# A change to a kernel

A Trainium2 kernel in raw Bass. Each change is traced through the code before it is run; then its result is given, and at the end why.

## The inputs

From the reference program:

~~~python
D_MODEL = 1024
BATCH = 1
SEQ = 1024
DEPTH = 2
DEC_BATCH = 1
DEC_SEQ = 32
PAST_LEN = 1024
CHUNK = 64
Q_BLOCK = 128
HEAD_DIM = 64
FOX_HEADS = 6
FOX_W = FOX_HEADS * HEAD_DIM
SWA_HEADS = 6
SWA_KV_HEADS = 2
SWA_GROUP = SWA_HEADS // SWA_KV_HEADS
SWA_W = SWA_HEADS * HEAD_DIM
SWA_KV_W = SWA_KV_HEADS * HEAD_DIM
WINDOW = 128
WINDOW_CHUNKS = WINDOW // CHUNK
MLA_HEADS = 4
MLA_Q_LORA = 256
MLA_KV_LORA = 128
MLA_NOPE = 64
MLA_ROPE = 32
MLA_V = 64
MLA_QK = MLA_NOPE + MLA_ROPE
MLA_W = MLA_HEADS * MLA_V
ROPE_BASE = 10000.0
MIX_W = FOX_W + SWA_W + MLA_W
D_FF = 2816
CONV_W = 3
EPS = 1e-6
NEG_INF = -1e30
IN_SIZES = (FOX_W, FOX_W, FOX_W, FOX_HEADS, SWA_W, SWA_KV_W, SWA_KV_W, MLA_Q_LORA, MLA_KV_LORA, MLA_ROPE)
IN_W = sum(IN_SIZES)
IN_CUTS = tuple(int(c) for c in np.cumsum(IN_SIZES)[:-1])
kernel_name = 'hybrid_fox_swa_mla_convffn_stream_step'
~~~

The reference program's inputs, by name, type and shape:

~~~text
x_prompt: float32 [1, 1024, 1024]
x_sample: float32 [1, 32, 1024]
cache_fox_k: float32 [2, 1, 1024, 6, 64]
cache_fox_v: float32 [2, 1, 1024, 6, 64]
cache_fox_logf: float32 [2, 1, 1024, 6]
cache_swa_k: float32 [2, 1, 128, 2, 64]
cache_swa_v: float32 [2, 1, 128, 2, 64]
cache_mla_ckv: float32 [2, 1, 1024, 128]
cache_mla_krope: float32 [2, 1, 1024, 32]
state_ffn_conv: float32 [2, 1, 2, 2816]
g_norm1: float32 [2, 1024]
w_in: float32 [2, 1024, 2214]
b_fox_f: float32 [2, 6]
g_fox_q: float32 [2, 64]
g_fox_k: float32 [2, 64]
g_swa_q: float32 [2, 64]
g_swa_k: float32 [2, 64]
swa_sinks: float32 [2, 6]
g_mla_cq: float32 [2, 256]
g_mla_ckv: float32 [2, 128]
w_mla_uq: float32 [2, 256, 384]
w_mla_ukv: float32 [2, 128, 512]
g_mla_q: float32 [2, 96]
g_mla_k: float32 [2, 96]
g_mix_out: float32 [2, 1024]
w_out: float32 [2, 1024, 1024]
g_norm2: float32 [2, 1024]
w_ffn_up: float32 [2, 1024, 5632]
w_ffn_conv: float32 [2, 3, 2816]
b_ffn_conv: float32 [2, 2816]
w_ffn_down: float32 [2, 2816, 1024]
~~~

## The kernel

This version passes the check below. Parts that the changes do not touch are left out, as marked.

~~~python
import math
from contextlib import ExitStack, contextmanager
import numpy as np
import concourse.bass as bass
from concourse import mybir
F32 = mybir.dt.float32
F32R = mybir.dt.float32r
ACT = mybir.ActivationFunctionType
ALU = mybir.AluOpType
AX = mybir.AxisListType.X
P = 128
D = 1024
# ... lines 13 to 15 left out
DEPTH = 2
# ... lines 17 to 19 left out
TT = QT + 1
# ... lines 21 to 28 left out
DFF = 2816
FC = DFF // P
CW = 3
# ... lines 32 to 36 left out
IN_W = 2214
WN = 246
WSTEPS = IN_W // WN
V_G1, V_G2, V_GM, V_CW, V_CB, V_ST = 0, 8, 16, 24, 24 + CW * FC, 24 + (CW + 1) * FC
V_N = V_ST + 2 * FC
# ... lines 42 to 45 left out
class Steps:
    def __init__(self, eng, sem, base=0):
        self.eng, self.sem, self.base, self.n = eng, sem, base, 0
# ... lines 49 to 52 left out
    def wait(self, n):
        self.eng.wait_ge(self.sem, self.base + n)
    def after(self, ins):
        self.wait(self.mark(ins))
def is_first(i):
    return isinstance(i, int) and i == 0
# ... lines 59 to 62 left out
C_ID, C_TRI, C_ONE, C_MFOX, C_MMLA, C_COS = 0, 128, 256, 384, 512, 640
# ... lines 64 to 103 left out
class Places:
# ... lines 105 to 110 left out
    WHI, WLO = 83776, 83776 + 24576
    SLOT = 8192
# ... lines 113 to 116 left out
    def at(self, name, shape, offset, dt=F32):
        return self.nc.alloc_sbuf_tensor_at(name, shape, dt, offset=self.base + offset, align_bytes=8)
FEATS = lambda k, l: [(V_G1, k.g_norm1[l].rearrange("(c p) -> c p", p=P)),
# ... lines 120 to 123 left out
class Rows:
    def __init__(self, k, lay):
        self.k, self.lay = k, lay
        sem = k.sems["vec"]
# ... lines 128 to 131 left out
    def load(self, sp):
        k, lay = self.k, self.lay
        for at, src in self.free:
            sp.dma_start(k.row[:, at:at + src.shape[1]], src[lay].partition_broadcast(P)).then_inc(self.rows_in, 16)
# ... lines 136 to 138 left out
        for at, n, d in ((R_FQ, HD, HD), (R_SQ, HD, HD), (R_MQ, MQK, MQK)):
            last = dve.tensor_scalar(row[:, at:at + n], row[:, at:at + n], float(d) ** -0.5, None, ALU.mult)
        last.then_inc(self.scaled, 1)
        dve.wait_ge(self.scaled, 1)
        mq = row[:, R_MQ:R_MQ + MQK]
        dve.tensor_tensor(mq, mq, row[:, R_MK:R_MK + MQK], ALU.mult).then_inc(self.scaled, 1)
class Load:
    def __init__(self, nc, k, places, bank):
        self.k, self.bank = k, bank
        sem = k.sems["tok"]
        (self.const_in, self.feats_in, self.vec_turned, self.vec_ready, self.tile_moved, self.turned, self.staged,
         self.gained, self.hi_done, self.lo_done, self.summed, self.rooted, self.inverted,
         self.cleared) = (sem[n] for n in ("const", "feat", "vt", "vr", "x", "t", "st", "g", "hi", "lo", "ss", "rt",
                                           "iv", "clr"))
        row = places.ROW_OF_PROJ
        self.xin = [places.at(f"xin{t}", [P, D], t * row) for t in range(TT)]
# ... lines 155 to 173 stand in the diff
        sp.dma_start(self.xin[t][0:n, :], src).then_inc(self.tile_moved[t], 16)
    def store(self, sp):
        for t in range(TT):
            n = self.rows(t)
            sp.wait_ge(self.staged, t + 1)
            sp.dma_start(self.k.x_dram[:, :, t * P:t * P + n], self.stage[t][:, :, :])\
                .then_inc(self.tile_moved[t], 16)
# ... lines 181 to 195 stand in the diff
        if t >= 2:
            pe.wait_ge(self.gained, t - 1)
            pe.wait_ge(self.staged, t - 1)
        for c in range(DC):
            last = pe.transpose(self.tile(t)[:, c, :], self.xin[t][0:n, c * P:(c + 1) * P], ident[0:n, 0:n])
        last.then_inc(self.turned, 1)
    def scalar_first(self, act):
        k = self.k
        act.wait_ge(self.const_in, 16)
# ... lines 205 to 226 stand in the diff
    def vector_first(self, dve):
        dve.memset(self.k.rs1[:, :], 1.0).then_inc(self.cleared, 1)
        dve.wait_ge(self.vec_ready, 1)
    def vector(self, dve, t):
        n, k = self.rows(t), self.k
        at = slice(t * P, t * P + n)
# ... lines 233 to 248 stand in the diff
    def scale_ready(self, act, t):
        act.wait_ge(self.inverted, t + 1)
        act.wait_ge(self.tile_moved[t], 32)
def norm(nc, k, xT, hi, lo, vec, gain, tag, groups, also):
    with ExitStack() as s:
        G, HC = len(groups), DC // 2
        T = lambda n, shape: s.enter_context(nc.sbuf_tensor(n + tag, shape, F32))
        sq, hf, rs = T("nsq", [P, 2, DC, TN]), T("nhf", [P, 2, DC, TN]), T("nrs", [P, 2, G, TN])
        ps = s.enter_context(nc.psum_tensor("nps" + tag, [P, 2, G, 512], F32))
        sem = k.sems["norm"]
        squared, pool_squared, summed, logged, inverted, normed, hi_done, low, pool_low = (sem[n] for n in
                                                         ("sq", "ps", "sum", "ln", "rs", "hf", "hi", "lo", "lp"))
        ones = k.const[:, C_ONE:C_ONE + P]
        group_of = [g for g, (a, b) in enumerate(groups) for c in range(a, b)]
        cols = lambda t: slice(t * TN, (t + 1) * TN)
        half = lambda h: slice(h * HC, (h + 1) * HC)
        shared = HC + HC // 2
        with nc.Block() as block:
# ... lines 267 to 270 left out
            def _(act):
                def square(t):
                    if t >= 2:
                        act.wait_ge(summed, t - 1)
                    act.activation(sq[:, t % 2, half(0)], xT[:, half(0), cols(t)], ACT.Square).then_inc(squared, 1)
                def inverse_root(t):
# ... lines 277 to 279 left out
                    for g, (a, b) in enumerate(groups):
                        act.activation(rs[:, t % 2, g, :], ps[:, t % 2, g, 0:TN], ACT.Ln, scale=1.0 / (P * (b - a)),
                                       bias=k.const[:, C_EPS:C_EPS + 1]).then_inc(logged, 1)
# ... lines 283 to 287 left out
                for t in range(NT):
# ... lines 289 to 292 left out
                    for h in range(2):
                        act.wait_ge(normed, DC * t + HC * (h + 1))
                        act.activation(hi[:, half(h), cols(t)], hf[:, t % 2, half(h)], ACT.Copy).then_inc(hi_done, 1)
# ... lines 296 to 308 left out
            def _(dve):
                def low_half(t):
                    dve.wait_ge(hi_done, 2 * t + 1)
                    dve.tensor_tensor(lo[:, half(0), cols(t)], hf[:, t % 2, half(0)],
                                      hi[:, half(0), cols(t)].bitcast(F32), ALU.subtract).then_inc(low, 1)
                for t in range(NT):
                    dve.wait_ge(inverted, t + 1)
                    if t >= 2:
                        dve.wait_ge(low, t - 1)
# ... lines 318 to 325 left out
                dve.wait_ge(hi_done, 2 * NT)
# ... lines 327 to 329 left out
            def _(pool):
# ... lines 331 to 338 left out
                for t in range(NT):
                    pool.wait_ge(hi_done, 2 * t + 2)
# ... lines 341 to 343 left out
                    pool.tensor_tensor(lo[:, own, cols(t)], hf[:, t % 2, own],
                                       hi[:, own, cols(t)].bitcast(F32), ALU.subtract).then_inc(pool_low, 1)
# ... lines 346 to 351 left out
class ProjectIn:
    NB = 3
    def __init__(self, nc, k, lay, places, bank, proj, beside, rows):
        self.k, self.lay, self.bank, self.proj, self.beside, self.rows = k, lay, bank, proj, beside, rows
        S = places.SLOT
# ... lines 357 to 359 left out
        self.wlo = [places.at(f"wlo{tag}{b}", [P, DC, WN], places.WLO + b * S, F32R) for b in range(2)]
        sem = k.sems["win"]
        self.raw_in, self.hi_done, self.lo_done, self.tile_done, self.tile_free = (
            sem[n] for n in ("raw", "hi", "lo", "done", "tf"))
        self.per = TT // self.NB
    def steps(self, eng, body, first=0):
        for b in range(first, 2):
            body(0, b, b)
        with eng.Fori(1, WSTEPS // 2) as i:
            for b in range(2):
                body(i, b, 2 * i + b)
        body(WSTEPS // 2, 0, WSTEPS - 1)
    def columns_ready(self, eng, upto):
        for b in range(self.NB):
            eng.wait_ge(self.tile_free[b], self.per * w_in_steps(upto))
    def load_first(self, sp, b):
        sp.dma_start(self.raw[b][:, :, :], w_in_block(self.k, self.lay, b)).then_inc(self.raw_in[b], 16)
    def load(self, sp):
        def body(i, b, step):
            if is_first(i):
                return
            sp.wait_ge(self.lo_done[b], i)
            sp.dma_start(self.raw[b][:, :, :], w_in_block(self.k, self.lay, step)).then_inc(self.raw_in[b], 16)
        self.steps(sp, body)
        self.beside.load_store(sp, self.columns_ready)
    def low(self, pool, i, b):
        pool.wait_ge(self.hi_done[b], i + 1)
        if not (is_first(i) and b == 0):
            pool.wait_ge(self.lo_done[1 - b], i + b)
        pool.tensor_tensor(self.wlo[b][:, :, :], self.raw[b][:, :, :], self.whi[b][:, :, :].bitcast(F32), ALU.subtract)\
            .then_inc(self.lo_done[b], 1)
    def pool(self, pool, first):
        self.steps(pool, lambda i, b, step: self.low(pool, i, b), first)
    def split(self, act, step):
        i, b = divmod(step, 2)
        act.wait_ge(self.raw_in[b], 16 * i + 16)
        act.activation(self.whi[b][:, :, :], self.raw[b][:, :, :], ACT.Copy).then_inc(self.hi_done[b], 1)
# ... lines 397 to 413 stand in the diff
                self.beside.scalar_fox(act)
# ... lines 415 to 420 stand in the diff
                if is_first(step):
                    front.tensor_tile(pe, t)
                if not (is_first(step) and t < NB):
                    pe.wait_ge(self.tile_free[t % NB], step * per + t // NB)
                at = slice(t * P, t * P + n)
                for c in range(DC):
                    for m, (a, w) in enumerate(((k.hi, self.whi), (k.hi, self.wlo), (k.lo, self.whi))):
                        last = pe.matmul(bank[0:n, t % NB, 0:WN], a[:, c, at], w[b][:, c, :],
                                         start=(c == 0 and m == 0), stop=(c == DC - 1 and m == 2))
# ... lines 430 to 436 stand in the diff
        if t == 0:
# ... lines 438 to 449 stand in the diff
        prep.use(bank[:, 3:5, :])
        rows, ld = Rows(k, 0), Load(nc, k, places, bank)
        pin = ProjectIn(nc, k, 0, places, bank, proj, prep, rows)
        front = FrontOfFirst(ld)
        with nc.Block() as block:
# ... lines 455 to 477 stand in the diff
                ld.vector_first(dve)
                for t in range(TT):
                    ld.vector(dve, t)
                    if t:
                        ld.vector_root(dve, t - 1)
                ld.vector_root(dve, TT - 1)
                rows.scale(dve)
                dve.wait_ge(ld.tile_moved[QT], 32)
                prep.vector(dve, pin.columns_ready)
# ... lines 487 to 497 stand in the diff
        self.summed, self.rooted, self.inverted = sem["sum"], sem["rt"], sem["iv"]
# ... lines 499 to 507 stand in the diff
                n = P if i < QT else DEC
                last = pe.matmul(self.bank[0:n, 5, 2 * i:2 * i + 1], tail.acc[:, i * P:i * P + n], ones,
                                 start=True, stop=True)
            last.then_inc(self.summed, 1)
    def scalar_tile(self, act, t):
        if t:
            return
        k, eps = self.k, self.k.const[:, C_EPS:C_EPS + 1]
        act.wait_ge(self.summed, 1)
        sums = self.bank[:, 5, 0:2 * TT].rearrange("p (t two) -> p t two", two=2)
        act.activation(k.rs1[:, 0:QT], sums[:, 0:QT, 0], ACT.Sqrt, scale=1.0 / D, bias=eps)
        act.activation(k.rs1[0:DEC, QT:TT], sums[0:DEC, QT:TT, 0], ACT.Sqrt, scale=1.0 / D, bias=eps[0:DEC])\
            .then_inc(self.rooted, 1)
# ... lines 521 to 527 left out
class Prepare:
# ... lines 529 to 537 left out
    def __init__(self, nc, k, lay, places, proj):
        self.k, self.lay, self.proj = k, lay, proj
        small = [places.SMALL]
        def T(n, shape):
            at = small[0]
            small[0] = at + 4 * math.prod(shape[1:])
# ... lines 544 to 551 left out
        self.turn = T("fturn", [P, 2, TT, ROPE // 2])
        sem = k.sems["fox"]
        self.cached, self.stored, self.act_steps, self.dve_steps = (sem[n] for n in ("cl", "st", "act", "dve"))
# ... lines 555 to 559 left out
    def load_store(self, sp, columns_ready):
# ... lines 561 to 563 left out
        def out(dst, src):
            sp.dma_start(dst, src).then_inc(self.stored, 16)
# ... lines 566 to 571 left out
        for dst, dst_s, src in ((k.mla_ckv_p, k.mla_ckv_s, self.ckv), (k.mla_krope_p, k.mla_krope_s, self.kr)):
# ... lines 573 to 595 left out
        own.after(act.activation(e, ax, ACT.Exp, scale=-1.0))
# ... lines 597 to 662 left out
        for at, row in ((FOXH, R_FK), (0, R_FQ)):
# ... lines 664 to 667 left out
class SwaHeads:
    def __init__(self, nc, k, lay, s, proj):
        NH = SWAH + SWAKV
        self.k, self.lay, self.proj = k, lay, proj
        self.sq = s.enter_context(nc.sbuf_tensor("ssq" + k.tag, [P, TT, NH, HD], F32))
        self.ss = s.enter_context(nc.sbuf_tensor("sss" + k.tag, [P, TT, NH], F32))
        self.heads = proj[:, :, O_SQ:O_SV].rearrange("p t (h d) -> p t h d", d=HD)
        sem = k.sems["swa"]
        self.pool_steps, self.summed, self.inverse_steps, self.stored = (sem[n] for n in ("p", "sum", "inv", "st"))
    def store(self, sp):
        k, lay = self.k, self.lay
        sp.wait_ge(self.pool_steps, 3)
        for dst, src in ((k.swa_k_s[lay, 0, WIN - DEC:WIN], self.proj[0:DEC, QT, O_SK:O_SV]),
                         (k.swa_k_p[lay, 0], self.proj[:, QT - 1, O_SK:O_SV])):
            sp.dma_start(dst.rearrange("t h d -> t (h d)"), src).then_inc(self.stored, 16)
        sp.wait_ge(self.stored, 32)
    def pool(self, pool):
        own = Steps(pool, self.pool_steps)
        own.after(pool.tensor_tensor(self.sq[:, :, :, :], self.heads, self.heads, ALU.mult))
        pool.wait_ge(self.inverse_steps, 2)
        for a, n, row in ((SWAH, SWAKV, R_SK), (0, SWAH, R_SQ)):
            v = self.heads[:, :, a:a + n]
            own.after(pool.tensor_tensor(v, v, bcast(self.ss[:, :, a:a + n], [P, TT, n, HD], 3), ALU.mult))
            own.after(pool.tensor_tensor(v, v, bcast(self.k.row[:, row:row + HD], [P, TT, n, HD], 1, 1), ALU.mult))
    def vector(self, dve):
        dve.wait_ge(self.pool_steps, 1)
        dve.tensor_reduce(self.ss[:, :, :], self.sq[:, :, :, :], AX, ALU.add).then_inc(self.summed, 1)
# ... lines 695 to 700 left out
def fox_rows(nc, k, prep, frow):
    with ExitStack() as s:
        ps = s.enter_context(nc.psum_tensor("fps" + k.tag, [P, 2, 512], F32))
        psF = s.enter_context(nc.psum_tensor("fpsF" + k.tag, [P, QT, P], F32))
        sem = k.sems["fox"]
# ... lines 706 to 736 left out
def attend_prompt(nc, k, kind, heads, kdim, q_of, k_of, v_of, kv_of, yT, yc, frow=None, alibi=None):
# ... lines 738 to 750 left out
    NU = len(units)
    sink = 1 if swa else 0
    with own_semaphores(nc, "att", "clr ld x xh xl s m e n t tl th o y d iv pn dc", [("row", 2)]) as sem, \
            ExitStack() as s:
        T = lambda n, shape, dt=F32: s.enter_context(nc.sbuf_tensor(n + kind + k.tag, shape, dt))
        qT = [T("qT" + n, [96, RQ, 2, P], F32R) for n in ("hi", "lo")]
        kT = [T("kT" + n, [96, 2, 2, SEQ], F32R) for n in ("hi", "lo")]
        NPR = 3
        pr = T("pr", [P, NPR, 2, 512])
        pT = T("pT", [P, 2, 2, 2 if swa else QT, P])
        st = T("st", [P, 3, NU, 2])
# ... lines 762 to 764 left out
        psS = s.enter_context(nc.psum_tensor("psS" + kind + k.tag, [P, 2, 2, 512], F32))
        psX = s.enter_context(nc.psum_tensor("psX" + kind + k.tag, [P, 2, 2, P], F32))
        psT = s.enter_context(nc.psum_tensor("psT" + kind + k.tag, [P, 8, P], F32))
        psO = s.enter_context(nc.psum_tensor("psO" + kind + k.tag, [P, 512], F32))
        (cleared, loaded, row_in, x_done, x_hi, x_lo, scored, maxed, expd, normed, turned, t_low, t_high, mixed,
         y_done, dve_steps, inverted, pool_normed, dve_cleared) = (sem[n] for n in ("clr", "ld", "row", "x", "xh", "xl", "s", "m", "e", "n", "t", "tl",
                                                "th", "o", "y", "d", "iv", "pn", "dc"))
        ident = k.const[:, C_ID:C_ID + P]
# ... lines 773 to 783 left out
        with nc.Block() as block:
# ... lines 785 to 892 left out
            def _(act):
# ... lines 894 to 901 left out
                for m in range(NU + 3):
# ... lines 903 to 912 left out
                    if m < NU:
# ... lines 914 to 918 left out
                        for n, e in enumerate(es):
                            src, dst = psS[:, m % 2], pr[:, m % NPR]
                            if len(es) == 2:
                                src, dst = src[:, n, :], dst[:, n, :]
                            else:
                                src, dst = (v.rearrange("p e n -> p (e n)") for v in (src, dst))
# ... lines 925 to 989 left out
def attend_sample(nc, k, kind, heads, q_new, kunits, kdim, row_of, tiles, loads, yT, yc, fs=None, beside=None):
# ... lines 991 to 995 left out
    G = (heads + 3) // 4
# ... lines 997 to 1003 left out
    with own_semaphores(nc, "smp", "z qt qd x k s d m e n t o y", [("in", 3), ("xo", 2), ("to", 2)]) as sem, \
            ExitStack() as s:
        T = lambda n, shape: s.enter_context(nc.sbuf_tensor(n + "_s" + kind + k.tag, shape, F32))
# ... lines 1007 to 1010 left out
        st = T("st", [P, 4, G])
# ... lines 1012 to 1015 left out
        psS = s.enter_context(nc.psum_tensor("psS_s" + kind + k.tag, [P, NPC, 512], F32))
        psX = s.enter_context(nc.psum_tensor("psX_s" + kind + k.tag, [P, 2, 4, P], F32))
# ... lines 1018 to 1022 left out
        ident = k.const[:, C_ID:C_ID + P]
        engines = (nc.scalar, nc.vector)
        def unload(eng, b):
            for j in range(b, J, 2):
# ... lines 1027 to 1032 left out
                for m, (i, cnt) in enumerate(parts):
                    o = offs[ts[i]]
                    if cnt:
                        src = psX[0:n, b, i:i + cnt, :].rearrange("p t n -> p (t n)")
                        ww = cnt * P
                    else:
                        ww = tiles[ts[i]][0]
                        src = psX[0:n, b, i, 0:ww]
# ... lines 1041 to 1063 left out
        with nc.Block() as block:
# ... lines 1065 to 1081 left out
            def _(pe):
# ... lines 1083 to 1086 left out
                for j, (u, ts) in enumerate(jobs):
# ... lines 1088 to 1092 left out
                    for n, t in enumerate(ts):
                        r = tiles[t][0]
                        src = fs[0:r, t, :] if u == "f" else tiles[t][1](u)
# ... lines 1096 to 1219 left out
def mla_prepare(nc, k, lay, proj, qm, km, vm):
    KT = 2 * QT + 1
    ORDER = [*range(QT), 2 * QT, *range(QT, 2 * QT)]
    half = ROPE // 2
    NS = 4
    with ExitStack() as s:
        T = lambda n, shape: s.enter_context(nc.sbuf_tensor("m" + n + k.tag, shape, F32))
# ... lines 1227 to 1232 left out
        psX = s.enter_context(nc.psum_tensor("mpsX" + k.tag, [P, 2, 512], F32))
# ... lines 1234 to 1239 left out
        ident = k.const[:, C_ID:C_ID + P]
# ... lines 1241 to 1247 left out
        with nc.Block() as block:
# ... lines 1249 to 1348 left out
            def _(pe):
                def turn(m):
                    n, t = latents(ORDER[m])
                    if m >= 2:
                        pe.wait_ge(x_out, m - 1)
                    for c in range(3):
                        if t is None and c < 2:
                            continue
                        src = (ckc[:, ORDER[m] - QT, :] if t is None else
                               (cq[0:n, t, c * P:(c + 1) * P] if c < 2 else ckv[0:n, t, :]))
                        last = pe.transpose(psX[:, m % 2, c * P:c * P + n], src, ident[0:n, 0:n])
                    last.then_inc(turned, 1)
# ... lines 1361 to 1382 left out
class ProjectOut:
    O = DC * NT
    def __init__(self, nc, k, lay, places, bank, raw, whi, wlo):
        self.k, self.lay, self.bank, self.raw = k, lay, bank, raw
        self.whi, self.wlo = whi[:, 2:4], wlo[:, 2:4]
        S, tag = places.SLOT, f"_{lay}"
# ... lines 1389 to 1421 left out
    def low(self, pool, m):
        b = m % 2
        pool.wait_ge(self.hi_w[b], m // 2 + 1)
        if m:
            pool.wait_ge(self.lo_w[1 - b], (m + 1) // 2)
        pool.tensor_tensor(self.wlo[:, b], self.raw[:, b], self.whi[:, b].bitcast(F32), ALU.subtract)\
            .then_inc(self.lo_w[b], 1)
# ... lines 1429 to 1453 left out
    def pool(self, pool, next_low):
        for m in range(DC):
            if m + 1 < DC:
                self.low(pool, m + 1)
            for t in range(NT):
                o = m * NT + t
                pool.wait_ge(self.squared, o + 1)
                acc, sq = self.rsb[:, self.cols(o)], self.sq[:, o % 2, :]
                if m == 0:
                    pool.tensor_copy(acc, sq).then_inc(self.squares_added, 1)
                else:
                    pool.wait_ge(self.squares_added, o - NT + 1)
                    pool.tensor_tensor(acc, acc, sq, ALU.add).then_inc(self.squares_added, 1)
            if m >= DC - 2:
                next_low(pool, m - DC + 2)
# ... lines 1469 to 1487 left out
        bank = self.bank
# ... lines 1489 to 1508 left out
class ConvFFN:
    PAIRS = FC // 2
    EXT = CW - 1
    RW = TOK + 2 * EXT
    CL = RW - EXT
    SB = SEQ + EXT
    A0, B0, D0, D1, A1, B1 = range(6)
    REST = SEQ - 2 * TN
    def __init__(self, nc, k, lay, places, bank, raw, whi, wlo, pout):
        self.k, self.lay, self.bank, self.raw, self.whi, self.wlo, self.pout = k, lay, bank, raw, whi, wlo, pout
# ... lines 1519 to 1527 left out
        sem = k.sems["ffn"]
# ... lines 1529 to 1534 left out
        vec = k.vec[lay]
        self.vec = vec
        self.vcw = vec[:, V_CW:V_CB].rearrange("p (w c) -> p w c", c=FC)
        self.vst = vec[:, V_ST:V_N].rearrange("p (t c) -> p t c", c=FC)
# ... lines 1539 to 1544 left out
    def load_first(self, sp, b):
        sp.dma_start(self.raw[:, b], up_block(self.k, self.lay, b * DFF)).then_inc(self.raw_in[b], 16)
# ... lines 1547 to 1552 left out
    def load(self, sp):
        def body(g, roles, n0):
            for o, r in enumerate(roles):
                if is_first(g) and o < 2:
                    continue
                if r in (self.D0, self.D1):
                    src = self.down[bass.ds(2 * (g - 1) + (r - self.D0), 1)].rearrange("j p m n -> p (j m) n")
                else:
                    col = (2 * g + (r >= self.A1)) * P + (DFF if r in (self.B0, self.B1) else 0)
                    src = up_block(self.k, self.lay, col)
# ... lines 1563 to 1576 left out
    def low(self, pool, n, o, r):
        if not is_first(n):
            pool.wait_ge(self.split, n)
        pool.wait_ge(self.hi_done, n + 1)
        pool.tensor_tensor(self.wlo[:, r], self.raw[:, o % 2], self.whi[:, r].bitcast(F32), ALU.subtract)\
            .then_inc(self.split, 1)
# ... lines 1583 to 1589 left out
    def pool(self, pool):
        A0, B0, D0, D1, A1, B1 = range(6)
        def body(g, n0, last=False):
            zero = is_first(g)
            if not zero:
                self.low(pool, n0 + 2, 0, D0)
                self.low(pool, n0 + 3, 1, D1)
            self.scale(pool, g, 0)
            at = n0 + (2 if zero else 4)
            self.low(pool, at, 0, A1)
            self.low(pool, at + 1, 1, B1)
            if not last:
                self.low(pool, at + 2, 0, A0)
                self.low(pool, at + 3, 1, B0)
            self.scale(pool, g, 1)
            if last:
                self.low(pool, at + 2, 0, D0)
                self.low(pool, at + 3, 1, D1)
        body(0, 0)
        with pool.Fori(1, self.PAIRS - 1) as g:
            body(g, self.before(g))
        body(self.PAIRS - 1, self.before(self.PAIRS - 1), last=True)
    def tensor(self, pe, behind):
        k, whi, wlo, bank, pout = self.k, self.whi, self.wlo, self.bank, self.pout
# ... lines 1614 to 1631 left out
        def up_chunk(g, e, n):
# ... lines 1633 to 1636 left out
            pe.wait_ge(self.split, n + 2)
# ... lines 1638 to 1650 left out
        with pe.Fori(1, self.PAIRS) as g:
            n0 = self.before(g)
            up_chunk(g, 0, n0)
            pe.wait_ge(self.split, n0 + 4)
# ... lines 1655 to 1660 left out
        pe.wait_ge(self.row_done, FC)
        pe.wait_ge(self.b_out, 6 * g)
        pe.transpose(bank[0:2 * self.EXT * FC, 5, 0:P], self.tail[:, :, :].rearrange("p t c -> p (t c)"),
                     k.const[:, C_ID:C_ID + P]).then_inc(self.t_done, 1)
        pe.wait_ge(self.split, self.before(g) + 2)
# ... lines 1666 to 1670 left out
    def high_first(self, act, b):
        act.wait_ge(self.raw_in[b], 16)
        act.activation(self.whi[:, (self.A0, self.B0)[b]], self.raw[:, b], ACT.Copy).then_inc(self.hi_done, 1)
    def scalar(self, act):
        A0, B0, D0, D1, A1, B1 = range(6)
        EXT, RW, SB, CL, PAIRS, ax, cb, uhi = self.EXT, self.RW, self.SB, self.CL, self.PAIRS, self.ax, self.cb, self.uhi
        act.wait_ge(self.cleared, 2)
        def high_weights(g, roles, o):
            peeled = isinstance(g, int)
            for r in roles:
# ... lines 1681 to 1691 left out
                act.activation(self.whi[:, r], self.raw[:, o % 2], ACT.Copy).then_inc(self.hi_done, 1)
                o += 1
        def rows_of(g, e):
# ... lines 1695 to 1697 left out
            act.activation(ax[:, e, SB:SB + EXT], self.vst[:, :, bass.ds(ch, 1)].rearrange("p t c -> p (t c)"),
                           ACT.Copy).then_inc(self.state_in, 1)
            act.wait_ge(self.a_out, 6 * g + (3 * e + NT))
            tl_v = lambda a: self.tail[:, a:a + EXT, bass.ds(ch, 1)].rearrange("p t c -> p (t c)")
            act.activation(tl_v(0), ax[:, e, SEQ:SEQ + EXT], ACT.Copy)
            act.activation(tl_v(EXT), ax[:, e, RW - EXT:RW], ACT.Copy).then_inc(self.row_done, 1)
            act.wait_ge(self.conv_done, 2 * g + (e + 1))
            act.activation(cb[:, e, :], cb[:, e, :], ACT.Gelu_apprx_tanh).then_inc(self.gelu_done, 1)
        def high_of(g, e):
# ... lines 1707 to 1710 left out
            act.activation(uhi[:, e, SEQ:TOK], cb[:, e, SB:CL], ACT.Copy).then_inc(self.u_hi, 1)
        def body(g, last=False):
# ... lines 1713 to 1729 left out
        act.activation(self.tl[:, :], self.bank[0:2 * EXT * FC, 5, 0:P], ACT.Copy).then_inc(self.t_out, 1)
    def vector(self, dve, behind):
        EXT, SB, CL, RW, REST, ax, cb, bank, rsb = (self.EXT, self.SB, self.CL, self.RW, self.REST, self.ax, self.cb,
                                                    self.bank, self.rsb)
# ... lines 1734 to 1738 left out
        def rows_of(g, e):
# ... lines 1740 to 1743 left out
            for t in range(NT):
                dve.wait_ge(self.a_done, 6 * g + (3 * e + t + 1))
                if t < NT - 1:
                    dve.tensor_tensor(ax[:, e, EXT + t * TN:EXT + (t + 1) * TN], bank[:, t, 0:TN],
                                      rsb[:, self.cols(t)], ALU.mult).then_inc(self.a_out, 1)
                else:
                    dve.tensor_tensor(ax[:, e, EXT + t * TN:EXT + SEQ], bank[:, t, 0:REST], rsb[:, t * TN:SEQ],
                                      ALU.mult)
                    dve.tensor_tensor(ax[:, e, SB + EXT:RW], bank[:, t, REST:TN], rsb[:, SEQ:TOK], ALU.mult)\
                       .then_inc(self.a_out, 1)
        def conv_of(g, e):
            ch = 2 * g + e
            own = Steps(dve, self.conv_steps, 4 * g + 2 * e)
            dve.wait_ge(self.a_out, 6 * g + (3 * e + NT))
# ... lines 1758 to 1778 left out
        def low_of(g, e):
# ... lines 1780 to 1783 left out
            dve.tensor_tensor(self.ulo[:, e, SEQ:TOK], cb[:, e, SB:CL], self.uhi[:, e, SEQ:TOK].bitcast(F32),
                              ALU.subtract).then_inc(self.u_lo, 1)
# ... lines 1786 to 1811 left out
class Tail:
    O = DC * NT
    def __init__(self, k, lay, ffn):
        self.k, self.ffn, self.gain = k, ffn, k.vec[lay + 1][:, V_G1:V_G1 + DC]
        self.acc, self.sq = ffn.pout.rsb, ffn.pout.sq
        sem = k.sems["next"]
        self.hi_done, self.lo_done, self.squared, self.squares_added, self.x_stored = (
            sem[n] for n in ("hi", "lo", "sq", "acc", "st"))
# ... lines 1820 to 1828 left out
    def scalar(self, act):
        for o in range(self.O):
# ... lines 1831 to 1833 left out
            act.activation(self.k.hi[:, m, at], x, ACT.Copy, scale=self.gain[:, m:m + 1]).then_inc(self.hi_done, 1)
            if o >= 2:
                act.wait_ge(self.squares_added, o - 1)
            act.activation(self.sq[:, o % 2, :], x, ACT.Square).then_inc(self.squared, 1)
    def low_part(self, dve, o):
        m, at = self.place(o)
        dve.wait_ge(self.hi_done, o + 1)
        dve.scalar_tensor_tensor(self.k.lo[:, m, at], self.ffn.xT[:, m, at], self.gain[:, m:m + 1],
                                 self.k.hi[:, m, at].bitcast(F32), ALU.mult, ALU.subtract).then_inc(self.lo_done, 1)
# ... lines 1843 to 1847 left out
    def pool(self, pool):
        for o in range(self.O):
            m, at = self.place(o)
            pool.wait_ge(self.squared, o + 1)
            acc, sq = self.acc[:, at], self.sq[:, o % 2, :]
            if m == 0:
                pool.tensor_copy(acc, sq).then_inc(self.squares_added, 1)
            else:
                pool.wait_ge(self.squares_added, o)
                pool.tensor_tensor(acc, acc, sq, ALU.add).then_inc(self.squares_added, 1)
class StoreTokens:
    NB = 3
    def __init__(self, nc, k, lay, places, bank, ffn):
        self.k, self.bank, self.ffn = k, bank, ffn
        self.xout = [places.at(f"xout{b}", [P, D], places.WHI + o) for b, o in enumerate((0, 4096, 16384))]
        sem = k.sems["out"]
# ... lines 1864 to 1869 left out
    def turn(self, pe, t):
        n, ident = self.rows(t), self.k.const[:, C_ID:C_ID + P]
        upto = DC * (1 + (t * P + n - 1) // TN)
        self.ffn.added(pe, upto - 2)
        self.ffn.added(pe, upto - 1)
        if t == 0:
            pe.wait_ge(self.ffn.t_out, 1)
        if t >= self.NB:
            pe.wait_ge(self.copied, t - self.NB + 1)
        for c in range(DC):
            last = pe.transpose(self.tile(t)[:, c * P:(c + 1) * P], self.ffn.xT[:, c, t * P:t * P + n], ident)
        last.then_inc(self.turned, 1)
# ... lines 1882 to 1884 left out
    def scalar(self, act):
        for t in range(TT):
# ... lines 1887 to 1889 left out
            act.activation(self.xout[t % self.NB][0:self.rows(t), :], self.tile(t), ACT.Copy).then_inc(self.copied, 1)
# ... lines 1891 to 1899 left out
def layer_out(nc, k, lay, places, y_hi, y_lo, raw, proj, prep):
    last = lay == DEPTH - 1
    with nc.psum_tensor(f"bank_b{lay}", [P, 8, 512], F32) as bank:
# ... lines 1903 to 1905 left out
        ffn = ConvFFN(nc, k, lay, places, bank, raw, whi, wlo, pout)
        if last:
            out = StoreTokens(nc, k, lay, places, bank, ffn)
        else:
            prep.use(bank[:, 3:5, :])
            rows, tail = Rows(k, lay + 1), Tail(k, lay, ffn)
            pin, front = ProjectIn(nc, k, lay + 1, places, bank, proj, prep, rows), FrontOfNext(k, bank, tail, ffn)
        with nc.Block() as block:
            @block.sync
            def _(sp):
# ... lines 1916 to 1924 left out
                else:
                    sp.wait_ge(ffn.b_done, 6 * ffn.PAIRS)
# ... lines 1927 to 1953 left out
            def _(dve):
# ... lines 1955 to 1957 left out
                else:
                    ffn.vector(dve, lambda o: tail.vector(dve, o))
                    front.vector(dve)
# ... lines 1961 to 1963 left out
                    prep.vector(dve, pin.columns_ready)
            @block.gpsimd
            def _(pool):
                pout.low(pool, 0)
                pout.pool(pool, ffn.low_first)
                ffn.pool(pool)
                if not last:
                    pin.low(pool, 0, 0)
                    tail.pool(pool)
                    pin.pool(pool, 1)
def restart(nc, sems):
    with nc.Block() as block:
        @block.gpsimd
        def _(pool):
            for x in sems:
                pool.sem_clear(x)
@contextmanager
def own_semaphores(nc, name, singles, several=()):
    with ExitStack() as s:
        one = lambda n: s.enter_context(nc.semaphore(f"{name}_{n}"))
        sem = {n: one(n) for n in singles.split()}
        for n, m in several:
            sem[n] = [one(f"{n}{i}") for i in range(m)]
        yield sem
        restart(nc, [x for v in sem.values() for x in (v if isinstance(v, list) else [v])])
def program(nc, k):
# ... lines 1990 to 1997 stand in the diff
        d = one(name, singles)
        for n, m in several:
            d[n] = many(f"{name}_{n}", m)
        for v in d.values():
            layer.extend(v if isinstance(v, list) else [v])
        k.sems[name] = d
    group("vec", "r d")
    group("norm", "sq ps sum ln rs hf hi lo lp")
    group("win", "", [("raw", 2), ("hi", 2), ("lo", 2), ("done", 3), ("tf", 3)])
    group("next", "sum rt iv hi lo sq acc st")
    group("fox", "cl st act dve f fc ft rh")
    group("swa", "p sum inv st")
    group("mla", "w c dve t xo q k qo ko ksq ksum qsum z inv")
    group("wout", "xh xl sq acc sum ln rs xa", [("raw", 2), ("hi", 2), ("lo", 2), ("x", 2), ("done", 2), ("add", 2),
                                              ("xo", 2)])
    group("ffn", "clr hi split a ao row cs conv gelu b bo uh ul t to st si sc", [("raw", 2), ("p", 2), ("po", 2)])
    with ExitStack() as s:
        T = lambda n, shape, dt=F32: s.enter_context(nc.sbuf_tensor(n, shape, dt))
        k.const = T("const", [P, C_N])
        k.identr, k.mfoxr, k.mmlar = (T(n, [P, P], F32R) for n in ("identr", "mfoxr", "mmlar"))
        k.vec, k.row, k.rs1 = [T(f"vec{l}", [P, V_N]) for l in range(DEPTH)], T("row", [P, R_N]), T("rs1", [P, TT + 1])
        places = Places(nc, nc.sbuf_base)
        k.hi = places.at("x_hi", [P, DC, TOK], places.HI, F32R)
        k.lo = places.at("x_lo", [P, DC, TOK], places.LO, F32R)
        proj = places.at("proj", [P, TT, IN_W], places.PROJ)
        prep = [Prepare(nc, k, l, places, proj) for l in range(DEPTH)]
        first_layer_in(nc, k, places, proj, prep[0])
        for lay in range(DEPTH):
            k.tag = f"_{lay}"
            y_hi, y_lo, raw = mixers(nc, k, lay, places, proj, prep[lay], layer)
            layer_out(nc, k, lay, places, y_hi, y_lo, raw, proj, prep[min(lay + 1, DEPTH - 1)])
def mixers(nc, k, lay, places, proj, prep, used):
    left, right = ExitStack(), ExitStack()
    def rt(n, shape, dt=F32, where=right):
        return where.enter_context(nc.sbuf_tensor(n + k.tag, shape, dt, side="right"))
    def keep(stack, n, size):
        stack.enter_context(nc.sbuf_tensor(n + k.tag, [P, size // 4], F32))
# ... lines 2035 to 2085 left out
    def first_blocks(sp):
        for b in range(2):
            sp.dma_start(raw[:, b], w_out_block(k, lay, b)).then_inc(k.sems["wout"]["raw"][b], 16)
# ... lines 2089 to 2117 left out
    for name, shape in _OUTS:
# ... lines 2119 to 2124 left out
~~~

## The check

Each version is built for the chip and then run in the instruction-level simulator with its race detector on. The run must end, and the outputs must be finite and agree with the reference within bounds. A version can fail by a data race, a semaphore race, a deadlock, NaN or inf, wrong values, a read of memory that it has not written, or a refusal by the build. The simulator fills memory that was never written with NaN and refuses most reads of bytes that still belong to an earlier tile.

## Change 1, to the kernel above

~~~diff
--- before.py
+++ after.py
@@ -155,19 +155,17 @@
         self.stage = [places.at(f"xst{t}", [P, DC, P if t < QT else DEC], t * row + 4 * D) for t in range(TT)]
         self.vst = places.at("vstage", [P, 4, P], QT * row + 5120)
         self.gx = places.at("gained", [P, DC, TOK], places.LO)
-        self.sqx = places.at("sqx", [P, D], places.WLO + places.SLOT)
         self.hi, self.lo = k.hi, k.lo
         self.rest = V_N - P
     def rows(self, t):
         return P if t < QT else DEC
-    def vectors(self, sp):
+    def vectors(self, sp, l):
         k, split = self.k, P - V_ST
-        for l in range(DEPTH):
-            for at, src in FEATS(k, l):
-                sp.dma_start(self.vst[at:at + src.shape[0], 2 * l, :], src).then_inc(self.feats_in, 16)
-            state = k.state_ffn_conv[l, 0].rearrange("t (c p) -> (t c) p", p=P)
-            sp.dma_start(self.vst[V_ST:P, 2 * l, :], state[0:split]).then_inc(self.feats_in, 16)
-            sp.dma_start(self.vst[0:self.rest, 2 * l + 1, :], state[split:2 * FC]).then_inc(self.feats_in, 16)
+        for at, src in FEATS(k, l):
+            sp.dma_start(self.vst[at:at + src.shape[0], 2 * l, :], src).then_inc(self.feats_in[l], 16)
+        state = k.state_ffn_conv[l, 0].rearrange("t (c p) -> (t c) p", p=P)
+        sp.dma_start(self.vst[V_ST:P, 2 * l, :], state[0:split]).then_inc(self.feats_in[l], 16)
+        sp.dma_start(self.vst[0:self.rest, 2 * l + 1, :], state[split:2 * FC]).then_inc(self.feats_in[l], 16)
     def tokens(self, sp, t):
         k, n = self.k, self.rows(t)
         src = k.x_prompt[t * P:t * P + n] if t < QT else k.x_sample
@@ -181,15 +179,15 @@
     def tile(self, t):
         return self.bank[:, 3 + 2 * (t % 2):5 + 2 * (t % 2), :].rearrange("p b n -> p (b n)").rearrange(
             "p (c n) -> p c n", n=P)[:, :, 0:self.rows(t)]
-    def turn_vectors(self, pe):
+    def turn_vectors(self, pe, l):
         ident = self.k.const[:, C_ID:C_ID + P]
         pe.wait_ge(self.const_in, 16)
-        pe.wait_ge(self.feats_in, 16 * 7 * DEPTH)
-        for l in range(DEPTH):
-            pe.transpose(self.bank[:, 7, 2 * l * P:(2 * l + 1) * P], self.vst[:, 2 * l, :], ident)
-            last = pe.transpose(self.bank[:, 7, (2 * l + 1) * P:(2 * l + 1) * P + self.rest],
-                                self.vst[0:self.rest, 2 * l + 1, :], ident[0:self.rest, 0:self.rest])
-        last.then_inc(self.vec_turned, 1)
+        pe.wait_ge(self.feats_in[l], 16 * 7)
+        if l:
+            pe.wait_ge(self.vec_ready, l)
+        pe.transpose(self.bank[:, 7, 2 * l * P:(2 * l + 1) * P], self.vst[:, 2 * l, :], ident)
+        pe.transpose(self.bank[:, 7, (2 * l + 1) * P:(2 * l + 1) * P + self.rest], self.vst[0:self.rest, 2 * l + 1, :],
+                     ident[0:self.rest, 0:self.rest]).then_inc(self.vec_turned, 1)
     def turn(self, pe, t):
         n, ident = self.rows(t), self.k.const[:, C_ID:C_ID + P]
         pe.wait_ge(self.tile_moved[t], 16)
@@ -205,22 +203,22 @@
         act.activation(k.identr[:, :], k.const[:, C_ID:C_ID + P], ACT.Copy)
         act.activation(k.mfoxr[:, :], k.const[:, C_MFOX:C_MFOX + P], ACT.Copy)
         act.activation(k.mmlar[:, :], k.const[:, C_MMLA:C_MMLA + P], ACT.Copy)
-        act.wait_ge(self.vec_turned, 1)
-        for l in range(DEPTH):
-            last = act.activation(k.vec[l][:, :], self.bank[:, 7, 2 * l * P:2 * l * P + V_N], ACT.Copy)
-        last.then_inc(self.vec_ready, 1)
+    def scalar_vectors(self, act, l):
+        act.wait_ge(self.vec_turned, l + 1)
+        act.activation(self.k.vec[l][:, :], self.bank[:, 7, 2 * l * P:2 * l * P + V_N], ACT.Copy)\
+            .then_inc(self.vec_ready, 1)
     def scalar(self, act, t):
         n, k = self.rows(t), self.k
+        act.wait_ge(self.gained, t + 1)
+        at = slice(t * P, t * P + n)
+        act.activation(self.hi[:, :, at], self.gx[:, :, at], ACT.Copy).then_inc(self.hi_done, 1)
         act.wait_ge(self.tile_moved[t], 16)
         if t:
             act.wait_ge(self.summed, t)
         else:
             act.wait_ge(self.cleared, 1)
-        act.activation(self.sqx[0:n, :], self.xin[t][0:n, :], ACT.Square,
+        act.activation(self.xin[t][0:n, :], self.xin[t][0:n, :], ACT.Square,
                        accum_out=k.rs1[0:n, t:t + 1]).then_inc(self.summed, 1)
-        act.wait_ge(self.gained, t + 1)
-        at = slice(t * P, t * P + n)
-        act.activation(self.hi[:, :, at], self.gx[:, :, at], ACT.Copy).then_inc(self.hi_done, 1)
         act.wait_ge(self.summed, t + 1)
         act.activation(k.rs1[:, t:t + 1], k.rs1[:, t:t + 1], ACT.Sqrt, scale=1.0 / D,
                        bias=k.const[:, C_EPS:C_EPS + 1]).then_inc(self.rooted, 1)
@@ -233,16 +231,18 @@
         dve.wait_ge(self.turned, t + 1)
         g = bcast(k.vec[0][:, V_G1:V_G1 + DC], [P, DC, n], 2)
         dve.tensor_tensor(self.gx[:, :, at], self.tile(t), g, ALU.mult).then_inc(self.gained, 1)
+        if t == 0:
+            self.low(dve, 0)
         dve.tensor_copy(self.stage[t][:, :, :], self.tile(t)).then_inc(self.staged, 1)
     def vector_root(self, dve, t):
         k = self.k
         dve.wait_ge(self.rooted, t + 1)
         dve.reciprocal(k.rs1[:, t:t + 1], k.rs1[:, t:t + 1]).then_inc(self.inverted, 1)
-    def pool(self, pool, t):
+    def low(self, eng, t):
         n = self.rows(t)
         at = slice(t * P, t * P + n)
-        pool.wait_ge(self.hi_done, t + 1)
-        pool.tensor_tensor(self.lo[:, :, at], self.gx[:, :, at], self.hi[:, :, at].bitcast(F32), ALU.subtract)\
+        eng.wait_ge(self.hi_done, t + 1)
+        eng.tensor_tensor(self.lo[:, :, at], self.gx[:, :, at], self.hi[:, :, at].bitcast(F32), ALU.subtract)\
             .then_inc(self.lo_done, 1)
     def split_to(self, pe, t):
         pe.wait_ge(self.lo_done, t + 1)
@@ -397,17 +397,17 @@
     def scalar(self, act, front):
         k, proj, per, NB = self.k, self.proj, self.per, self.NB
         for step in range(WSTEPS):
-            if step + 1 < WSTEPS and not (step == 0 and front.splits_late):
+            if step + 1 < WSTEPS and step:
                 self.split(act, step + 1)
             for t in range(TT):
                 n, col = P if t < QT else DEC, w_in_column(step)
                 if step == 0:
                     front.scalar_tile(act, t)
+                    if t == front.splits_at:
+                        self.split(act, 1)
                 act.wait_ge(self.tile_done[t % NB], step * per + (t // NB + 1))
                 act.activation(proj[0:n, t, col:col + WN], self.bank[0:n, t % NB, 0:WN], ACT.Copy,
                                scale=k.rs1[0:n, t:t + 1]).then_inc(self.tile_free[t % NB], 1)
-            if step == 0 and front.splits_late:
-                self.split(act, 1)
             if step == w_in_steps(IN_W):
                 self.beside.scalar_latents(act)
             if step == w_in_steps(O_G + FOXH):
@@ -415,6 +415,8 @@
     def tensor(self, pe, front):
         k, per, NB, bank = self.k, self.per, self.NB, self.bank
         def body(i, b, step):
+            if is_first(step):
+                front.tensor_first(pe)
             pe.wait_ge(self.lo_done[b], i + 1)
             for t in range(TT):
                 n = P if t < QT else DEC
@@ -430,7 +432,7 @@
                 last.then_inc(self.tile_done[t % NB], 1)
         self.steps(pe, body)
 class FrontOfFirst:
-    splits_late = True
+    splits_at = 5
     def __init__(self, load):
         self.ld = load
     def scalar_tile(self, act, t):
@@ -438,12 +440,17 @@
             self.ld.scalar(act, 0)
         if t + 1 < TT:
             self.ld.scalar(act, t + 1)
+        if t == 3:
+            self.ld.scalar_vectors(act, 1)
         self.ld.scale_ready(act, t)
+    def tensor_first(self, pe):
+        self.ld.turn(pe, 0)
+        self.ld.turn(pe, 1)
     def tensor_tile(self, pe, t):
-        if t == 0:
-            self.ld.turn(pe, 0)
-        if t + 1 < TT:
+        if t and t + 1 < TT:
             self.ld.turn(pe, t + 1)
+        if t == 2:
+            self.ld.turn_vectors(pe, 1)
         self.ld.split_to(pe, t)
 def first_layer_in(nc, k, places, proj, prep):
     with nc.psum_tensor("bank_a", [P, 8, 512], F32) as bank:
@@ -455,23 +462,25 @@
             @block.sync
             def _(sp):
                 sp.dma_start(k.const[:, :], k.consts).then_inc(ld.const_in, 16)
-                ld.vectors(sp)
+                pin.load_first(sp, 0)
                 ld.tokens(sp, 0)
-                pin.load_first(sp, 0)
+                ld.vectors(sp, 0)
                 for t in range(1, TT):
                     ld.tokens(sp, t)
+                ld.vectors(sp, 1)
                 pin.load_first(sp, 1)
                 rows.load(sp)
                 ld.store(sp)
                 pin.load(sp)
             @block.tensor
             def _(pe):
-                ld.turn_vectors(pe)
+                ld.turn_vectors(pe, 0)
                 pin.tensor(pe, front)
             @block.scalar
             def _(act):
                 ld.scalar_first(act)
                 pin.split(act, 0)
+                ld.scalar_vectors(act, 0)
                 pin.scalar(act, front)
             @block.vector
             def _(dve):
@@ -487,11 +496,14 @@
             @block.gpsimd
             def _(pool):
                 pin.low(pool, 0, 0)
-                for t in range(TT):
-                    ld.pool(pool, t)
+                for t in range(1, TT):
+                    ld.low(pool, t)
                 pin.pool(pool, 1)
 class FrontOfNext:
-    splits_late = False
+    splits_at = 0
+    def tensor_first(self, pe):
+        pe.wait_ge(self.ffn.a_out, 6 * self.ffn.PAIRS)
+        pe.wait_ge(self.ffn.t_out, 1)
     def __init__(self, k, bank, tail, ffn):
         self.k, self.bank, self.tail, self.ffn = k, bank, tail, ffn
         sem = k.sems["next"]
@@ -499,9 +511,6 @@
     def tensor_tile(self, pe, t):
         tail, ones = self.tail, self.k.const[:, C_ONE:C_ONE + 1]
         pe.wait_ge(tail.lo_done, DC * (1 + (min(t * P + P, TOK) - 1) // TN))
-        if t == 0:
-            pe.wait_ge(self.ffn.a_out, 6 * self.ffn.PAIRS)
-            pe.wait_ge(self.ffn.t_out, 1)
         if t == 2:
             pe.wait_ge(tail.squares_added, DC * NT)
             for i in range(TT):
@@ -1990,8 +1999,8 @@
     alloc = lambda n: nc.alloc_semaphore(n)
     many = lambda n, m: [alloc(f"{n}{i}") for i in range(m)]
     one = lambda name, singles: {n: alloc(f"{name}_{n}") for n in singles.split()}
-    k.sems = {"tok": one("tok", "const feat vt vr t st g hi lo ss rt iv clr"), "out": one("out", "t c")}
-    k.sems["tok"]["x"] = many("tok_x", TT)
+    k.sems = {"tok": one("tok", "const vt vr t st g hi lo ss rt iv clr"), "out": one("out", "t c")}
+    k.sems["tok"]["x"], k.sems["tok"]["feat"] = many("tok_x", TT), many("tok_feat", DEPTH)
     k.sems["out"]["s"] = many("out_stored", StoreTokens.NB)
     layer = []
     def group(name, singles, several=()):
~~~

### Trace

1. Hunks in order.
- Load: `sqx` (at `WLO + SLOT`) is removed. `vectors` becomes per-layer, with `feats_in[l]`.
- `turn_vectors(pe, l)`: waits for 16*7 on its own semaphore, waits on `vec_ready` for l=1, writes bank 7, and increments `vec_turned` once per layer.
- `scalar_vectors(act, l)`: copies bank 7 to `k.vec[l]` and increments `vec_ready`.
- `scalar`: the hi copy moves ahead of Square, and Square now writes `xin[t]` in place.
- `vector`: tile 0's low part runs on DVE. `pool` becomes `low(eng, t)`.
- ProjectIn.scalar: `split(act, 1)` moves to tile `splits_at` (5, or 0 in the next layer).
- ProjectIn.tensor: adds `tensor_first`. FrontOfFirst turns tiles 0 and 1 there, and the layer 1 vectors at t=2.
- Block: SP queue order, PE, ACT and Pool calls.
- FrontOfNext: two waits move into `tensor_first`. Semaphores: `feat` becomes a list of 2.

2. Do the vector counts and bytes agree? V_ST = 24 + 4*22 = 112, V_N = 156, split = 16, rest = 28. State has 44 rows, 16 + 28. The old total of 7*DEPTH gives seven DMAs per layer, so 112 on `feats_in[l]` is the full sum. Only those seven DMAs increment it. The unpacking `sem[n] for n in (... "feat" ...)` takes the list, and `k.sems["tok"]["feat"]` is set in `program` before Load is built.

3. Bank 7. Layer 0 writes columns 0..127 and 128..155; the copy reads 0..155, all written. Layer 1 writes 256..383 and 384..411 and reads 256..411. Could PE write layer 1 while ACT reads layer 0 in the same bank? `pe.wait_ge(self.vec_ready, l)` with l=1 comes after ACT's first copy. ACT's second copy waits `vec_turned` 2. `tile(t)` covers banks 3,4 or 5,6, and the matmuls use 0..2, so nothing else enters bank 7. A transpose's flag clearing touches bank 7 only, where nothing accumulates.

4. vst bytes. A row is 2214*4 = 8856 bytes. In row QT, `stage[8]` takes 4096..5119 and vst 5120..7167, inside the row. Does a projection evacuation hit vst before PE reads layer 1's part? Only `proj[.., 8, ..]` uses row 8. ACT writes it at t=8, after `scalar_vectors(1)` at t=3 waited `vec_turned` 2. That settles the overlay.

5. In-place Square. Readers of `xin[t]` are PE's transposes and Square itself; the store reads `stage[t]`. Can ACT overwrite xin while PE still transposes? ACT now first executes `act.wait_ge(self.gained, t + 1)`. DVE increments `gained` only after `turned` t+1, which the last transpose of tile t raises, and the Trainium skill's TensorE page says matmuls complete in program order. Hence no overlap. The DMA's arrival is covered by `tile_moved[t]` >= 16. `stage[t]` starts 4096 bytes on, just past xin's D*4 bytes. The evacuation into row t follows `summed` t+1, so Square has finished.

6. rs1: t=0 waits `cleared`, later tiles wait `summed` t. Sqrt waits `summed` t+1. The hi copy needs only `gx`, guarded by `gained`. Unchanged hazards.

7. DVE low for tile 0. `gx` and `lo` both stand at `places.LO`. DVE writes gx(0) and raises gained to 1; ACT copies to hi and raises hi_done to 1; DVE waits 1, then subtracts into the same bytes. The same-engine read-after-write is carried through ACT's semaphore. The fp32 operands are both in SBUF at partition 0, the same form as `low_half` in `norm` on DVE.

8. `lo_done` now has two incrementing engines. Could Pool's increment for tile 1 satisfy PE's wait for 1 in place of DVE's? Pool waits `hi_done` 2; ACT raises it after `gained` 2; DVE issues gx(1) after low(0). VectorE is a strict FIFO, and its next op does not start until the pipe empties, so low(0) comes before gx(1). The chain orders the increments: value 1 is DVE's, 2..9 are Pool's. Not a semaphore race on this chain.

9. Start-up by hand. SP: const, raw[0], tokens 0, vectors 0, tokens 1..8, vectors 1, raw[1], rows, stores. PE: vectors 0, turn(0), turn(1), then the weight wait `lo_done[0]` 1. ACT: constants, split 0, vec[0] copy, hi(0), Square(0), Sqrt(0), hi(1), Square(1), Sqrt(1), `scale_ready(0)`. DVE: gx(0), low(0), stage(0), gx(1), stage(1), root(0). `scale_ready(0)` needs root(0) and store 0; both need only things already issued. PE matmuls tile 0 after lo_done 1. No wait points back.

10. Middle: PE t=1 does turn(2), needing gained 1 and staged 1, which protect banks 3,4. It then waits lo_done 2, needing hi(1), issued by ACT in its t=0. PE t=2: turn(3), vectors 1 (vec_ready is already 1), lo_done 3, needing hi(2) from ACT t=1. ACT t=1 waits gained 3, from turn(2), already past. PE t=3: turn(4), lo_done 4, then `tile_free[0]` 1 from ACT t=0. ACT t=3: scalar(4) needs turned 5, which precedes PE's matmul wait; vec_turned 2 was raised at PE t=2. Last: PE t=7 turns tile 8, needing gained 7 and staged 7. PE t=8 skips the turn and waits lo_done 9; ACT issued hi(8) in its t=7. The cycle check closes.

11. Split of step 1 at t=5: it reads raw[1] after `raw_in[1]` 16 and raises `hi_done[1]`. Pool comes to low(0,1) after tile 8, and PE's step 1 waits on it. wlo[1] has lost its other tenant, `sqx`. The condition `step + 1 < WSTEPS and step` covers 2..8, so each split occurs once. The placement lines of raw and whi are left out; nothing printed puts them over xin, gx or hi.

12. Next layer. `tensor_first` waits `a_out` and `t_out`, then the weight wait, then tail.lo_done. The old code had those same waits in another order with no PE instruction between them. `splits_at = 0` puts split(1) after `scalar_tile(0)`, which waits for `summed` raised at PE t=2. PE tiles 0 and 1 need no `tile_free` and no split of step 1, so that wait is met.

13. Does anyone read `k.vec[1]` too early? Printed uses are by `Tail` and the layer 1 objects, in later Blocks, and mfoxr crosses Blocks without a semaphore in the same way. In this block DVE needs only vec[0], covered by `vec_ready` 1.

14. Weighing: no printed line leads to a fault. The riskiest new access is the in-place Square over bytes that PE transposes, closed by the moved `act.wait_ge(self.gained, t + 1)`. Second is the two-engine `lo_done`, ordered through gained and hi_done. The forecast is that the version passes.

Verdict before the run: it passes the check (chance of passing: 88 in 100).

### Result

The version passed the check. It also gave the right result on a Trainium2 chip.

## Why change 1 passed

A near version failed with a data race:

~~~text
RaceCondition: Single-core race (core 0)
WRITE(wlo_01_94) without proper synchronization with prior op WRITE(sqx_88) which is Activation instruction #40, but this WRITE is only synchronized with Activation instructions through #39.
Prior Instruction I-1572 : ACT Activation wait:S[tok_ss]>=8 out=[dt.float32@sqx_88_set:[[1024, 32], [1, 1024]], dt.float32@rs1_set+8:[[10, 32], [1, 1]]] in=[dt.float32@xin8_76_set:[[1024, 32], [1, 1024]], 0, 1, 0] func=ActivationFunctionType.Square  update:S[tok_ss]++1
[cut]
~~~

From that version to this one:

~~~diff
--- before.py
+++ after.py
@@ -156,5 +156,4 @@
         self.vst = places.at("vstage", [P, 4, P], QT * row + 5120)
         self.gx = places.at("gained", [P, DC, TOK], places.LO)
-        self.sqx = places.at("sqx", [P, D], places.WLO + places.SLOT)
         self.hi, self.lo = k.hi, k.lo
         self.rest = V_N - P
@@ -219,5 +218,5 @@
         else:
             act.wait_ge(self.cleared, 1)
-        act.activation(self.sqx[0:n, :], self.xin[t][0:n, :], ACT.Square,
+        act.activation(self.xin[t][0:n, :], self.xin[t][0:n, :], ACT.Square,
                        accum_out=k.rs1[0:n, t:t + 1]).then_inc(self.summed, 1)
         act.wait_ge(self.summed, t + 1)
~~~

The easiest break is the scratch for Square. `sqx` stood at `places.WLO + places.SLOT`, the bytes of `wlo[1]`. With `splits_at = 5`, `split(act, 1)` is issued after `scalar(6)`, before the Squares of tiles 7 and 8, so `hi_done[1]` no longer covers them. The hi copy now precedes Square, so Pool's wait in `low` for tile 8 reaches ACT's work only up to that copy, which leaves out the Square of tile 8.

The near version's message fits: the WRITE of `wlo_01_94` is synchronized "only ... through #39", while the Square of tile 8 (`xin8_76_set`, `wait:S[tok_ss]>=8`) is #40. #39 is likely tile 8's hi copy. Before change 1, Square preceded the hi copy and the late split followed every tile, which protected the pair.

The passing version drops `sqx` and writes `self.xin[t][0:n, :]` in place. PE's transposes read those bytes, but `act.wait_ge(self.gained, t + 1)` now comes first. DVE raises `gained` after `turned`, so the reads are over. The `summed` and `rooted`/`inverted` chain puts Square before the evacuation into that row of `proj`.

The deciding rule, that a write over bytes another engine has accessed needs proper synchronization reaching that access, comes from the message; the overlap comes from the code.

The trace in hindsight. The forecast was right. Step 5 decided it, with step 11 noting that `wlo[1]` lost its tenant `sqx`, though without deriving the race this avoids. Step 8 is false in "its next op does not start until the pipe empties": the Trainium skill's VectorE page says a next op that is not held starts earlier, and that the DRAIN is no visibility fence. The order there rests on DVE's FIFO, and the passing run raised no complaint about `lo_done`. Steps 11 and 13 rested partly on left-out lines: the placement of `raw` and `whi`, and the later readers of `k.vec[1]` and `mfoxr`. The simulator pass and the separate right result on the chip leave no fault showing from either.

To carry over. When a reordering moves a scratch write after the instruction whose semaphore the next tenant of those bytes waits on, recheck that wait for the last tile. If the scratch is replaced by an in-place write, check that every reader of the input has finished first.
